# A change to a kernel

A Trainium2 kernel in raw Bass. Each change is traced through the code before it is run; then its result is given, and at the end why.

## The inputs

From the reference program:

~~~python
D_MODEL = 1024
BATCH = 1
SEQ = 512
DEPTH = 1
DEC_BATCH = 8
DEC_SEQ = 4
PAST_LEN = 4096
PAGE_SIZE = 128
CONF_DIM = D_MODEL // 2
CONF_KW = 31
SSM_DINNER = D_MODEL
SSM_HEADDIM = 64
SSM_HEADS = SSM_DINNER // SSM_HEADDIM
SSM_GROUPS = 2
SSM_DSTATE = 128
SSM_KW = 4
SSM_CHUNK = 128
SSM_CONV_DIM = SSM_DINNER + 2 * SSM_GROUPS * SSM_DSTATE
GMLP_DIM = D_MODEL // 2
GMLP_GROUPS = 4
GMLP_CHUNK = 128
D_FF = 2816
FFN_KW = 3
N_BRANCH = 3
EPS = 1e-6
IN_DIM = 2 * CONF_DIM + SSM_DINNER + SSM_CONV_DIM + SSM_HEADS + 2 * GMLP_DIM
kernel_name = "hybrid_conformer_ssd_gmlp_decoder_step"
~~~

The reference program's inputs, by name, type and shape:

~~~text
x_prompt: float32 [1, 512, 1024]
x_sample: float32 [8, 4, 1024]
state_conv_a: float32 [1, 8, 30, 512]
state_ssm: float32 [1, 8, 16, 64, 128]
state_conv_ssm: float32 [1, 8, 3, 1536]
state_conv_ffn: float32 [1, 8, 2, 2816]
norm1_g: float32 [1, 1024]
w_in: float32 [1, 1024, 4624]
w_gate: float32 [1, 1024, 3072]
b_gate: float32 [1, 3072]
conf_conv_w: float32 [1, 31, 512]
conf_conv_b: float32 [1, 512]
conf_ln_g: float32 [1, 512]
conf_ln_b: float32 [1, 512]
conf_w_out: float32 [1, 512, 1024]
ssm_conv_w: float32 [1, 4, 1536]
ssm_conv_b: float32 [1, 1536]
ssm_dt_bias: float32 [1, 16]
ssm_a_log: float32 [1, 16]
ssm_d: float32 [1, 16]
ssm_norm_g: float32 [1, 1024]
ssm_w_out: float32 [1, 1024, 1024]
gmlp_ln_g: float32 [1, 512]
gmlp_ln_b: float32 [1, 512]
gmlp_w_s: float32 [1, 4, 128, 128]
gmlp_b_s: float32 [1, 4, 128]
gmlp_w_out: float32 [1, 512, 1024]
w_o: float32 [1, 1024, 1024]
norm2_g: float32 [1, 1024]
ffn_w_up: float32 [1, 1024, 5632]
ffn_conv_w: float32 [1, 3, 2816]
ffn_conv_b: float32 [1, 2816]
ffn_w_down: float32 [1, 2816, 1024]
final_norm_g: float32 [1024]
~~~

## The kernel

This version passes the check below. Parts that the changes do not touch are left out, as marked.

~~~python
from contextlib import ExitStack
import numpy as np
import concourse.bass as bass
from concourse import mybir
F32 = mybir.dt.float32
F32R = mybir.dt.float32r
ACT = mybir.ActivationFunctionType
ALU = mybir.AluOpType
P = 128
D, SEQ, NB, TS = 1024, 512, 8, 4
SMP = NB * TS
TOK = SEQ + SMP
HALF = TOK // 2
KD = D // P
CONF, CKW = 512, 31
HEADS, HD, STATE, SKW, XBC = 16, 64, 128, 4, 1536
# ... lines 17 to 20 left out
CH = 128
NCH = SEQ // CH
EPS = 1e-6
SLOTS = 4
WARM = (24, 2, 3, 8)
SAMPLES_AFTER = (0, 0, 0, 1, 1, 2, 2, 2)
H0_BUFS = 4
TAPS_A = (7, 7)
TAPS_V = 6
TAPS_U = (3, 5, 5, 2)
# ... lines 31 to 37 stand in the diff
    ("VU", 2, (8, 8, 8, 8), 1),
    ("X", 3, (8, 8, 8, 8), 1),
    ("G2", 4, (8, 4, 8, 4), 1),
    ("G0", 4, (8, 4, 8, 4), 1),
    ("Z", 2, (8, 8, 8, 8), 1),
    ("G1", 4, (8, 8, 8, 8), 1),
# ... lines 44 to 49 left out
class Phase:
    def __init__(self, name, quads, kb, per_block, quad0, pair0):
        self.name, self.quads, self.kb, self.per_block = name, quads, kb, per_block
        self.quad0, self.pair0 = quad0, pair0
        self.pairs_per_quad = 2 // per_block
    def pair(self, i, s):
        if self.per_block == 2:
            return i + self.pair0
        return i * 2 + (self.pair0 + s // 2)
    def acc(self, s):
        return s // 2 if self.per_block == 2 else s % 2
def phases():
    out, q, p = {}, 0, 0
    for name, quads, kb, per_block in PHASES:
        out[name] = Phase(name, quads, kb, per_block, q, p)
# ... lines 65 to 94 left out
def build(nc, ins, outs):
    ph = phases()
    order = [x[0] for x in PHASES]
    with ExitStack() as ctx:
# ... lines 99 to 101 left out
        def sem(name):
            if name not in sems:
                sems[name] = ctx.enter_context(nc.semaphore(name))
            return sems[name]
# ... lines 106 to 111 left out
        xbc = sb("xbc", [P, 12, TOK])
        u_sb = sb("u_sb", [P, 4, TOK])
        mixed = sb("mixed", [P, KD, TOK])
# ... lines 115 to 135 left out
        def carve(tensor, *shapes):
            out, o = [], 0
            for parts, *dims in shapes:
                n = int(np.prod(dims))
                v = tensor[0:parts, o:o + n]
                if len(dims) == 2:
                    v = v.rearrange("p (a b) -> p a b", a=dims[0])
                out.append(v)
                o += n
            assert o <= tensor.shape[1]
            return out
        u_flat = u_sb[:, :, :].rearrange("p j n -> p (j n)")
        ca_flat = ca[:, :, :].rearrange("p j n -> p (j n)")
        v_sb = mixed[:, 0:4]
        (line_a,) = carve(part1, (P, 4, line(CKW)))
        vnat, ws_t, bs, ws_s = carve(part2, (P, 5, CONF), (P, 4, CH), (P, 4, CH), (SMP, 4, SMP))
# ... lines 152 to 158 stand in the diff
        z_s = vnat[:, 0].rearrange("p (a n) -> p a n", n=SMP)[:, 0:KD]
        xdt_s, xw_s, cbm_s = carve(part1, (SMP, D), (SMP, D), (SMP, 2, SMP))
        b_stack, b_alone, xw_stack = carve(branch[:, 12:16].rearrange("p j n -> p (j n)"),
                                           (96, 2 * STATE), (96, 2, 2 * STATE), (96, D))
        ident, tri, ones = consts[:, 0], consts[:, 1], consts[:, 2]
        X_DT, ABS, EXPN, RATIO, RATIO2, POLY, TO_END, DT, ADT, A_CUM, TOTAL, DECAY = range(12)
        def param(name, j):
            if isinstance(j, int):
                return params[:, PARAM_AT[name] + j:PARAM_AT[name] + j + 1]
# ... lines 168 to 173 stand in the diff
        accs = ctx.enter_context(nc.psum_tensor("accs", [P, 2, 2, 512], F32))
        misc = ctx.enter_context(nc.psum_tensor("misc", [P, 4, 512], F32))
        stat = misc[:, 0:2, 0:HALF]
        def acc(a):
            return accs[:, a, :, 0:HALF]
        def halves(ap):
            return ap.rearrange("p (h n) -> p h n", h=2)
# ... lines 181 to 194 left out
        w_landed = [sem(f"w_landed{s}") for s in range(SLOTS)]
        w_hi = [sem(f"w_hi{s}") for s in range(SLOTS)]
        w_lo = [sem(f"w_lo{s}") for s in range(SLOTS)]
        acc_full = [sem(f"acc_full{a}") for a in range(2)]
        acc_free = [sem(f"acc_free{a}") for a in range(2)]
# ... lines 200 to 234 left out
        def head_groups():
            out, h = [], 0
            for n in HEADS_AFTER:
                out.append(range(h, h + n))
                h += n
            assert h == HEADS
            return out
# ... lines 242 to 248 left out
        def act_quad(act, p, i, ahead, evac, between=None):
            for s in range(p.per_block - 1, SLOTS, p.per_block):
                a = p.acc(s)
                act.wait_ge(acc_full[a], p.pair(i, s) + 1)
# ... lines 253 to 261 left out
        def act_phase(act, name, evac, unroll=False, between=None):
            p = ph[name]
            if unroll:
                for i in range(p.quads - 1):
                    act_quad(act, p, i, (p, i + 1), evac, between)
            else:
                loop(act, 0, p.quads - 1, lambda i: act_quad(act, p, i, (p, i + 1), evac, between))
            act_quad(act, p, p.quads - 1, after(p), evac, between)
        def pe_quad(pe, p, i, rhs, ready=None, between=None):
            for s in range(SLOTS):
                a = p.acc(s)
                first, last = s % p.per_block == 0, s % p.per_block == p.per_block - 1
                pe.wait_ge(w_lo[s], i + (p.quad0 + 1))
                if first:
                    wait(pe, acc_free[a], p.pair(i, s))
# ... lines 277 to 284 stand in the diff
                if last:
                    mm.then_inc(acc_full[a], 1)
                if between is not None:
                    between(s)
        def pe_phase(pe, name, rhs, ready=None):
# ... lines 290 to 292 left out
            loop(pe, 0 if ready is None else 1, p.quads, lambda i: pe_quad(pe, p, i, rhs))
        def tokens(half):
            return slice(half * HALF, (half + 1) * HALF)
        def h_rhs(s, k, part, half):
            return h_split[:, k, part, tokens(half)]
# ... lines 298 to 324 left out
        def _(sp):
            for j in range(KD):
                sp.dma_start(xbc[:, j], ins["x"][:, j]).then_inc(sem(f"x_landed{j}"), 16)
# ... lines 328 to 352 left out
            sp.wait_ge(acc_free[1], 4)
# ... lines 354 to 363 left out
            load_phase(sp, "G0")
            sp.wait_ge(sem("chunk_state"), 2 * NCH)
            sp.dma_start(outs["ssm_p"], h_chunk[:, NCH - 1]).then_inc(sem("stored_h"), 16)
            def load_h0(b):
# ... lines 368 to 376 stand in the diff
            for b in range(NB):
                r = b % H0_BUFS
                sp.wait_ge(sem("h0_new"), 2 * (b + 1))
                sp.dma_start(outs["ssm_s"][b], h0[r]).then_inc(sem(f"h0_stored{r}"), 16)
                if b + H0_BUFS < NB:
                    sp.wait_ge(sem(f"h0_stored{r}"), 16)
                    load_h0(b + H0_BUFS)
            load_phase(sp, "G1", first=1)
            for j in range(KD):
                sp.wait_ge(sem("ssm_f32"), j + 1)
                sp.dma_start(xbc[:, j], ins["x"][:, j]).then_inc(sem(f"x_landed{j}"), 16)
# ... lines 388 to 391 left out
            for j in range(KD):
                sp.wait_ge(sem("y_done"), j + 1)
                sp.dma_start(outs["y"][:, j], xbc[:, j]).then_inc(sem("stored_y"), 16)
# ... lines 395 to 402 left out
        def _(pool):
            def pool_phase(name, work):
# ... lines 405 to 411 left out
                loop(pool, 0, p.quads - 1, lambda i: quad(i, (p, i + 1)))
                quad(p.quads - 1, after(p))
# ... lines 414 to 427 left out
            def lo_odd(name, dst):
                for j in range(1, KD, 2):
                    pool.wait_ge(sem(name + "_hi"), j + 1)
                    hi, lo = dst(j)
                    pool.tensor_tensor(lo, norm_block(j), hi.bitcast(F32), ALU.subtract).then_inc(sem(name + "_lo_odd"), 1)
            split_lo(pool, ph["A"], 0, 0)
            split_lo(pool, ph["A"], 0, 1)
            lo_odd("n1", h_parts)
            split_lo(pool, ph["A"], 0, 2)
# ... lines 437 to 455 stand in the diff
                pool.wait_ge(sem("s_off"), b + 1)
                decayed(pool, b, 0).then_inc(sem("h0_decayed"), 1)
            p = ph["Z"]
            for i in range(p.quads):
                for s in range(SLOTS):
                    q, j = (p, i + 1) if i + 1 < p.quads else after(p)
                    split_lo(pool, q, j, s)
                    for b in sample_groups()[4 * i + s]:
# ... lines 464 to 470 stand in the diff
            history(hist_f, 0, 0, FKW, sem("f_conv"), FKW, sem("f_hist"))
            history(hist_f, 1, 1, FKW, sem("f_conv"), FKW, sem("f_hist"))
            def up(name, f0):
                p = ph[name]
                def work(i, r):
                    f = i * 2 + (f0 + r)
                    pool.wait_ge(acc_free[0], p.pair(i, 2 * r) + 1)
# ... lines 478 to 486 left out
        def _(act):
# ... lines 488 to 499 left out
            for j in range(KD):
# ... lines 501 to 503 left out
                act.activation(T(j % 2), xbc[:, j], ACT.Square).then_inc(sem("n1_sq"), 1)
# ... lines 505 to 510 left out
            def evac_a(i, s):
                if s % 2 == 0:
                    wait(act, acc_free[1], 2 * i + s // 2 - 1)
                    act.activation(halves(T(s // 2)), acc(0), ACT.Sigmoid).then_inc(acc_free[0], 1)
            act_phase(act, "A", evac_a, unroll=True)
            def evac_vu(i, s):
                a = s % 2
                act.activation(halves((v_sb if i == 0 else u_sb)[:, s]), acc(a), ACT.Gelu_apprx_tanh)\
                    .then_inc(acc_free[a], 1)
            act_phase(act, "VU", evac_vu, unroll=True)
            def to_line(a, r, k):
                for n, (src, dst) in enumerate(zip(acc_pieces(a), line_pieces(temps[:, r], k))):
                    ins_ = act.activation(dst, src, ACT.Copy)
                ins_.then_inc(acc_free[a], 1)
# ... lines 525 to 530 left out
            def evac_x(i, s):
                b = 4 * i + s
                wait(act, sem("x_conv"), (SKW - 1) * (b - 1))
                if b < 2:
                    act.wait_ge(acc_free[1], 4)
# ... lines 536 to 539 left out
                act.wait_ge(acc_free[s % 2], ph["X"].pair(i, s) + 1)
# ... lines 541 to 545 left out
            def beside_x(i, s):
# ... lines 547 to 555 left out
                if b == 5:
                    act.wait_ge(sem("dt_abs"), 1)
                    act.activation(small[:, EXPN], small[:, ABS], ACT.Exp, scale=-1.0).then_inc(sem("dt_exp"), 1)
                    act.activation(bias_rows[:, 1], bias_rows[:, 1], ACT.Exp).then_inc(sem("dt_exp"), 1)
# ... lines 560 to 575 left out
            def evac_branch(name, g, n0):
                def evac(i, s):
                    j = i * 2 + s // 2
                    if s % 2 == 0:
                        if g == 2:
                            wait(act, acc_free[1], ph["G2"].pair0 + j - 1 if j >= 2 else 0)
                        else:
# ... lines 583 to 589 stand in the diff
            def beside_g2(i, s):
                if (i, s) == (0, 2):
                    act.wait_ge(sem("to_end_arg"), 2)
                    act.activation(small[:, TO_END], small[:, TO_END], ACT.Exp).then_inc(sem("dec_exp"), 1)
                    act.activation(small[:, DECAY, 0:NCH * HEADS], small[:, TOTAL, 0:NCH * HEADS], ACT.Exp)\
# ... lines 595 to 616 left out
            ev = evac_branch("G2", 2, 0)
            for i in range(p.quads):
                act_quad(act, p, i, (p, i + 1) if i + 1 < p.quads else after(p), ev, beside_g2)
            groups = head_groups()
# ... lines 621 to 630 stand in the diff
                act_quad(act, p, i, (p, i + 1) if i + 1 < p.quads else after(p), ev, beside_g0)
            act.wait_ge(sem("merged"), 8)
            def evac_z(i, s):
                b = 4 * i + s
                wait(act, sem("yz"), b - 1)
                act.activation(halves(T(s % 2)), acc(s % 2), ACT.Silu).then_inc(acc_free[s % 2], 1)
            def beside_z(i, s):
# ... lines 638 to 641 left out
                if (i, s) == (0, 2):
                    act.wait_ge(sem("s_diff"), 1)
                    act.activation(temps[0:SMP, 4, 0:512], temps[0:SMP, 4, 0:512], ACT.Exp).then_inc(sem("s_exp"), 1)
                    act.activation(T(5, 512), misc[:, 0], ACT.Exp).then_inc(sem("s_exp"), 1)
# ... lines 646 to 648 left out
            act_phase(act, "Z", evac_z, unroll=True, between=beside_z)
            sqrt_table()
            root("ns", D)
            hi_blocks("ssm", KD, norm_block, lambda j: branch[:, ssm_at(j)[0]])
            ev = evac_branch("G1", 1, 8)
            p = ph["G1"]
            act_quad(act, p, 0, (p, 1), ev)
            loop(act, 1, 3, lambda i: act_quad(act, p, i, (p, i + 1), ev))
            def merged_hi(blocks):
                for j in blocks:
                    act.wait_ge(sem("merged"), 9 + j)
                    act.activation(branch[:, mixed_at(j)[0]], mixed[:, j], ACT.Copy).then_inc(sem("mx_hi"), 1)
# ... lines 661 to 667 left out
            def up(name, f0):
                p = ph[name]
                def quad(i, ahead):
                    for r in range(2):
                        f = i * 2 + (f0 + r)
                        s = 2 * r
                        act.wait_ge(acc_full[0], p.pair(i, s) + 1)
# ... lines 675 to 681 left out
                        act.wait_ge(acc_full[1], p.pair(i, s) + 1)
                        split_hi(act, ahead[0], ahead[1], s + 1)
                        act.wait_ge(acc_free[1], p.pair(i, s) + 1)
# ... lines 685 to 699 left out
        def _(pe):
            def channel_sum(src, done):
                for half in range(2):
                    mm = pe.matmul(misc[:, half, 0:HALF], ones, src[:, tokens(half)], start=True, stop=True)
                mm.then_inc(done, 1)
            groups = [(h * HALF + o, n) for h in range(2) for o, n in ((0, P), (P, P), (HALF - P, HALF - 2 * P))]
            def token_sum(src):
                for c, (t0, _) in enumerate(groups):
                    mm = pe.matmul(misc[:, 3, c:c + 1], src[:, t0:t0 + P], ones[:, 0:1], start=True, stop=True)
                mm.then_inc(sem("rms_sum"), 1)
# ... lines 710 to 712 left out
            def spread_rms(name):
                pe.wait_ge(sem("rms_inverse"), nth(name))
                for c, (t0, n) in enumerate(groups):
                    at = t0 % HALF + P - n
                    mm = pe.matmul(misc[:, c // 3, at:at + n], rms[:, 1, c:c + 1].to_broadcast([P, P]),
                                   ident[:, P - n:P], start=True, stop=True)
                mm.then_inc(sem("rms_spread"), 1)
# ... lines 720 to 746 left out
            def turn_vn():
                pe.wait_ge(sem("vn_done"), 4)
                for c in range(NCH):
                    if c == 2:
                        pe.wait_ge(sem("dt_read"), 1)
                    for j in range(4):
                        mm = pe.transpose(misc[:, c, j * P:(j + 1) * P], v_sb[:, j, c * CH:(c + 1) * CH], ident)
                    mm.then_inc(sem("v_turned"), 1)
            def turn_vn_samples():
                pe.wait_ge(sem("vnat"), 1)
                for j in range(4):
                    mm = pe.transpose(misc[0:SMP, 0, j * P:(j + 1) * P], v_sb[:, j, SEQ:TOK], ident)
                mm.then_inc(sem("v_turned"), 1)
            def mix_tokens(pieces):
                pe.wait_ge(sem("vnat"), NCH + 1)
                pe.wait_ge(sem("ws_masked"), 2)
                for g in pieces:
                    b0 = 2 * (g % 2)
# ... lines 765 to 788 left out
            def turn_xb(c):
# ... lines 790 to 792 left out
                elif c < NCH:
                    pe.wait_ge(sem("xdt"), 2 * c)
                    pe.wait_ge(sem("bnat"), c)
                rows, cols = (P, slice(c * CH, (c + 1) * CH)) if c < NCH else (SMP, slice(SEQ, TOK))
                for j in range(KD):
                    pe.transpose(misc[0:rows, j // 4, (j % 4) * P:(j % 4 + 1) * P], xbc[:, j, cols], ident)
                for g in range(2):
                    mm = pe.transpose(misc[0:rows, 2, g * P:(g + 1) * P], xbc[:, 8 + g, cols], ident)
                mm.then_inc(sem("xb_turned"), 1)
            def chunk_sum(c):
                if c == 0:
                    pe.wait_ge(sem("xdt"), 2 * NCH)
                    pe.wait_ge(sem("bnat"), NCH)
                pe.wait_ge(sem("xw"), c + 1)
                for g in range(2):
                    b0 = 2 * (c % 2) + g
                    if c >= 2:
                        pe.wait_ge(sem("chunk_state"), 2 * (c - 2) + g + 1)
                    pe.matmul(misc[:, b0], bnat[:, c, g * STATE:(g + 1) * STATE], xw[:, c % 2, g * 512:(g + 1) * 512],
                              start=True, stop=True).then_inc(sem("chunk_sum"), 1)
            def cb_products():
                for g in range(2):
                    pe.wait_ge(sem("chunk_state"), 4 + 1 + g)
                    for c in range(NCH):
                        cols = slice(c * CH, (c + 1) * CH)
                        mm = pe.matmul(misc[:, g, cols], xbc[:, 8 + g, cols], xbc[:, 10 + g, cols],
                                       start=True, stop=True)
                    mm.then_inc(sem("cb"), 1)
            def spread(h):
                if h == 0:
                    pe.wait_ge(sem("cbm"), 2)
                if h >= 2:
# ... lines 825 to 846 stand in the diff
                    for n, (wp, xp) in enumerate(((0, 0), (0, 1), (1, 0))):
                        for bank, cols in ((2, slice(0, SEQ)), (1, slice(SEQ, TOK))):
                            mm = pe.matmul(misc[0:HEADS, bank, 0:cols.stop - cols.start], w_dt_split[:, wp, k],
                                           h_split[:, k, xp, cols],
                                           start=(k == 0 and n == 0), stop=(k == KD - 1 and n == 2))
                mm.then_inc(sem("dt_sum"), 1)
# ... lines 853 to 899 left out
            for i in range(p.quads):
                pe_quad(pe, p, i, rhs, in_order("gm_lo", {1: 0}) if i == 0 else None, beside_g2(i))
            heads = head_groups()
            def beside_g0(i):
                def between(s):
                    if i == 0:
                        chunk_sum(s)
                    if (i, s) == (1, 0):
# ... lines 908 to 914 stand in the diff
            p = ph["G0"]
            rhs = merge_rhs(conf_at)
            for i in range(p.quads):
                pe_quad(pe, p, i, rhs, in_order("cf_lo", {1: 0}) if i == 0 else None, beside_g0(i))
            def turn_samples():
                pe.wait_ge(sem("a_exp"), HEADS)
                pe.wait_ge(sem("y_sum"), 8)
                turn_xb(NCH)
                for g in range(2):
                    mm = pe.matmul(misc[0:SMP, 3, g * SMP:(g + 1) * SMP], xbc[:, 8 + g, SEQ:TOK],
                                   xbc[:, 10 + g, SEQ:TOK], start=True, stop=True)
                mm.then_inc(sem("cb"), 1)
            def spread_samples():
                pe.wait_ge(sem("xdt"), 2 * NCH + 2)
                for h in range(HEADS):
                    mm = pe.matmul(misc[:, 0, h * SMP:(h + 1) * SMP], head_of[0:48, h:h + 1].to_broadcast([48, P]),
                                   a_split[0:48, SEQ:TOK], start=True, stop=True)
                mm.then_inc(sem("s_spread"), 1)
            def y_new_tokens():
                pe.wait_ge(sem("s_mix"), 1)
                pe.wait_ge(sem("b_masked"), 1)
                for h in range(HEADS):
                    rows = slice((h % 2) * HD, (h % 2 + 1) * HD)
                    mm = pe.matmul(misc[rows, 2, 256 + (h // 2) * SMP:256 + (h // 2 + 1) * SMP], xdt_s[:, h * HD:(h + 1) * HD],
                                   temps[0:SMP, 4, h * SMP:(h + 1) * SMP], start=True, stop=True)
                mm.then_inc(sem("s_diag"), 1)
            def sample_state(b):
                if b == 0:
                    pe.wait_ge(sem("cbm"), 3)
                    pe.wait_ge(sem("xw_split"), 1)
                pe.wait_ge(sem(f"h0_landed{b % H0_BUFS}"), 16 * (b // H0_BUFS + 1))
                for j in range(KD):
                    g = j // 4
                    mm = pe.matmul(misc[:, 2, j * SMP + TS * b:j * SMP + TS * b + TS],
                                   h0[b % H0_BUFS][:, j * P:(j + 1) * P],
                                   xbc[:, 10 + g, SEQ + TS * b:SEQ + TS * b + TS], start=True, stop=True)
                mm.then_inc(sem("s_off"), 1)
# ... lines 952 to 957 left out
                    pe.matmul(misc[:, sum_bank(b, g)], b_alone[:, b % 2, g * STATE:(g + 1) * STATE],
                              xw_stack[:, g * 512:(g + 1) * 512],
                              start=True, stop=True).then_inc(sem("s_sum"), 1)
            def beside_z(i):
# ... lines 962 to 968 stand in the diff
                        spread_samples()
                    if (i, s) == (0, 3):
                        y_new_tokens()
                    for b in sample_groups()[4 * i + s]:
                        sample_state(b)
                return between
            for i in range(ph["Z"].quads):
                pe_quad(pe, ph["Z"], i, h_rhs, between=beside_z(i))
# ... lines 977 to 983 left out
            pe_quad(pe, ph["G1"], 0, merge_rhs(ssm_at), lo_ready("ssm", (1,)), norm_ssm)
            loop(pe, 1, ph["G1"].quads, lambda i: pe_quad(pe, ph["G1"], i, merge_rhs(ssm_at)))
# ... lines 986 to 1002 left out
        def _(dve):
            chained = [0]
            def link(ins_):
                chained[0] += 1
                ins_.then_inc(sem("dve_chain"), 1)
# ... lines 1008 to 1027 left out
            for j in range(1, KD):
# ... lines 1029 to 1031 left out
                dve.tensor_tensor(T(2), T(0) if j == 1 else T(2), T(j % 2), ALU.add).then_inc(sem("n1_added"), 1)
# ... lines 1033 to 1043 left out
            def lo(name, i, s):
                split_lo(dve, ph[name], i, s)
# ... lines 1046 to 1055 left out
            def conf_taps(n):
                for _ in range(n):
# ... lines 1058 to 1065 left out
                    if t == 0:
                        ins_ = dve.tensor_scalar(dst, src, w, param("conf_b", b), ALU.mult, ALU.add)
                    else:
                        dve.wait_ge(sem("dve_chain"), tap_at[b])
                        ins_ = dve.scalar_tensor_tensor(out=dst, in0=src, scalar=w, in1=dst,
# ... lines 1071 to 1073 left out
                    ins_.then_inc(sem("dve_chain"), 1)
            products = mixed[:, 4:6].rearrange("p r n -> p (r n)")[:, 0:SMP * CKW]\
                .rearrange("p (b t k) -> p b t k", b=NB, t=TS)
            def conf_samples(b):
                ln = samples(line_a[:, b], CKW - 1 + SEQ, CKW)
                w = params[:, PARAM_AT["conf_w"] + b * CKW:PARAM_AT["conf_w"] + (b + 1) * CKW]
                for t in range(TS):
                    ins_ = dve.tensor_tensor(products[:, :, t], ln[:, :, t:t + CKW],
# ... lines 1082 to 1087 left out
                dve.tensor_scalar(new, new, param("conf_b", b), None, ALU.add).then_inc(sem("dve_chain"), 1)
            dve.wait_ge(sem("zeros_a"), 1)
            dve.wait_ge(sem("hist_a_landed"), 64)
            for b in range(4):
                lo_ahead("A", b // 2, 2 * (b % 2))
                conf_taps(TAPS_A[0])
                dve.wait_ge(acc_full[1], b + 1)
                dve.wait_ge(acc_free[0], b + 1)
                for src, sig, dst in zip(acc_pieces(1), [T(b % 2)[:, 0:HALF], T(b % 2)[:, HALF:SEQ],
                                                         T(b % 2)[:, SEQ:].rearrange("p (b t) -> p b t", b=NB)],
                                         line_pieces(line_a[:, b], CKW)):
                    ins_ = dve.tensor_tensor(dst, src, sig, ALU.mult)
                ins_.then_inc(acc_free[1], 1)
                dve.wait_ge(acc_free[1], b + 1)
# ... lines 1102 to 1125 left out
            def four_sum(src, done):
                link(dve.tensor_tensor(T(4), src[:, 0], src[:, 1], ALU.add))
                link(dve.tensor_tensor(T(4), T(4), src[:, 2], ALU.add))
                dve.tensor_tensor(T(4), T(4), src[:, 3], ALU.add).then_inc(done, 1)
            def center(src, name):
                dve.wait_ge(sem(name + "_mean"), 1)
                for j in range(4):
                    ins_ = dve.scalar_tensor_tensor(out=halves(src[:, j]), in0=stat, scalar=-1.0 / CONF,
# ... lines 1134 to 1136 left out
                for j in range(1, 4):
                    link(dve.tensor_tensor(T(5), src[:, j], src[:, j], ALU.mult))
                    ins_ = dve.tensor_tensor(T(4), T(4), T(5), ALU.add)
                    if j < 3:
                        link(ins_)
                ins_.then_inc(sem(name + "_sq"), 1)
# ... lines 1143 to 1188 left out
            def gmlp_mixed(g):
                b0 = 2 * (g % 2)
# ... lines 1191 to 1221 left out
            for s in range(SLOTS):
# ... lines 1223 to 1227 left out
                if s == 0:
                    dve.wait_ge(acc_free[0], 6)
                    dve.wait_ge(acc_free[1], 6)
# ... lines 1231 to 1261 left out
            def merge_first(j):
                p = ph["G2"]
                dve.wait_ge(acc_free[0], p.pair0 + j + 1)
                dve.wait_ge(acc_full[1], p.pair0 + j + 1)
# ... lines 1266 to 1268 left out
                dve.tensor_tensor(halves(mixed[:, j]), acc(1), halves(T(j % 2)), ALU.mult).then_inc(acc_free[1], 1)
# ... lines 1270 to 1305 left out
            def x_times_dt(c):
                rows = P if c < NCH else SMP
                dve.wait_ge(sem("xb_turned"), c + 1)
                for r in range(2):
                    dst = (xdt[:, c] if c < NCH else xdt_s)[:, r * 512:(r + 1) * 512]
                    dve.tensor_tensor(dst.rearrange("p (h d) -> p h d", h=8),
                                      misc[0:rows, r].rearrange("p (h d) -> p h d", h=8),
                                      small[0:rows, DT, c * HEADS + 8 * r:c * HEADS + 8 * r + 8].unsqueeze(2)
                                      .to_broadcast([rows, 8, HD]), ALU.mult).then_inc(sem("xdt"), 1)
            def x_to_end(c):
                dve.wait_ge(sem("xdt"), 2 * (c + 1))
                if 2 <= c < NCH:
                    dve.wait_ge(sem("chunk_sum"), 2 * (c - 1))
                rows, dst, src = (P, xw[:, c % 2], xdt[:, c]) if c < NCH else (SMP, xw_s, xdt_s)
                dve.tensor_tensor(dst.rearrange("p (h d) -> p h d", h=HEADS), src.rearrange("p (h d) -> p h d", h=HEADS),
                                  small[0:rows, TO_END, c * HEADS:(c + 1) * HEADS].unsqueeze(2)
                                  .to_broadcast([rows, HEADS, HD]), ALU.mult).then_inc(sem("xw"), 1)
            def chunk_state(c):
                for g in range(2):
                    cols = slice(g * 512, (g + 1) * 512)
                    bank = misc[:, 2 * (c % 2) + g]
                    dve.wait_ge(sem("chunk_sum"), 2 * c + g + 1)
                    if c == 0:
                        dve.tensor_copy(h_chunk[:, 0, cols], bank).then_inc(sem("chunk_state"), 1)
# ... lines 1330 to 1332 left out
                    link(dve.tensor_tensor(T(4 + g, 512).rearrange("p (h d) -> p h d", h=8),
                                           h_chunk[:, c - 1, cols].rearrange("p (h d) -> p h d", h=8),
                                           dec.unsqueeze(2).to_broadcast([P, 8, HD]), ALU.mult))
                    dve.tensor_tensor(h_chunk[:, c, cols], T(4 + g, 512), bank, ALU.add).then_inc(sem("chunk_state"), 1)
            dve.wait_ge(sem("dec_exp"), 2)
            for c in range(NCH):
                g2_slot(3, c)
# ... lines 1340 to 1349 stand in the diff
                                  misc[:, g].rearrange("p (c i) -> p c i", c=NCH),
                                  tri.unsqueeze(1).to_broadcast([P, NCH, CH]), ALU.mult).then_inc(sem("cbm"), 1)
# ... lines 1352 to 1385 stand in the diff
                link(dve.tensor_tensor(y, y, T(b % 2, SEQ), ALU.mult))
                dve.tensor_copy(z_s[:, b], temps[:, b % 2, SEQ:TOK]).then_inc(sem("yz"), 1)
                if b:
                    link(dve.tensor_tensor(T(3, SEQ), y, y, ALU.mult))
                    link(dve.tensor_tensor(T(2, SEQ), T(2, SEQ), T(3, SEQ), ALU.add))
# ... lines 1391 to 1395 left out
            def sample_decays():
# ... lines 1397 to 1404 left out
                for g in range(2):
                    half = mixs[:, g * 256:(g + 1) * 256].rearrange("p (h i) -> p h i", h=8)
                    ins_ = dve.tensor_tensor(half, half, cbm_s[:, g].unsqueeze(1).to_broadcast([SMP, 8, SMP]), ALU.mult)
                ins_.then_inc(sem("s_mix"), 1)
            def new_state(b):
# ... lines 1410 to 1417 left out
                for g in range(2):
# ... lines 1419 to 1421 left out
                    dve.tensor_tensor(hv, hv, misc[:, sum_bank(b, g)], ALU.add).then_inc(sem("h0_new"), 1)
            for k in range(KD):
                y_times_z(k)
                if k == 1:
# ... lines 1426 to 1428 left out
                    dve.tensor_tensor(cbm_s, misc[0:SMP, 3, 0:2 * SMP].rearrange("p (g i) -> p g i", g=2),
                                      mask_s[:, 0].unsqueeze(1).to_broadcast([SMP, 2, SMP]), ALU.mult)\
                        .then_inc(sem("cbm"), 1)
                    dve.wait_ge(sem("cbm"), 3)
# ... lines 1433 to 1447 left out
            for r in range(2):
                rows = slice(r * HD, (r + 1) * HD)
                ins_ = dve.tensor_tensor(ys[rows].rearrange("p (j i) -> p j i", j=KD),
# ... lines 1451 to 1455 left out
            for j in range(KD):
                ins_ = dve.scalar_tensor_tensor(out=xbc[:, j, SEQ:TOK], in0=xbc[:, j, SEQ:TOK],
# ... lines 1458 to 1463 left out
            for n in (4, 2, 1):
                dst = ys[:, 0:n * SMP] if n > 1 else temps[:, 2, SEQ:TOK]
                ins_ = dve.tensor_tensor(dst, ys[:, 0:n * SMP], ys[:, n * SMP:2 * n * SMP], ALU.add)
                if n > 1:
                    link(ins_)
            ins_.then_inc(sem("yz_sq"), 1)
            def sum_squares(j, last, done):
                dst = T(5) if j == 0 else T(4)
                link(dve.tensor_tensor(dst, xbc[:, j], xbc[:, j], ALU.mult))
                if j:
                    ins_ = dve.tensor_tensor(T(5), T(5), T(4), ALU.add)
                    if last:
                        ins_.then_inc(done, 1)
# ... lines 1477 to 1486 left out
            for j in range(KD):
                a = j % 2
                dve.wait_ge(sem(f"x_landed{j}"), 32)
                dve.wait_ge(acc_full[a], p.pair0 + j // 2 + 1)
                dve.tensor_tensor(halves(xbc[:, j]), acc(a), halves(xbc[:, j]), ALU.add).then_inc(acc_free[a], 1)
                dve.wait_ge(acc_free[a], p.pair0 + j // 2 + 1)
# ... lines 1493 to 1496 left out
            def up(name, f0):
                p = ph[name]
                def quad(i):
                    for r in range(2):
                        f = i * 2 + (f0 + r)
                        pair = p.pair(i, 2 * r)
                        dve.wait_ge(acc_free[0], pair + 1)
# ... lines 1504 to 1514 left out
                        dve.wait_ge(acc_full[1], pair + 1)
                        prod = T(4 + r)
                        for src, sil, dst in zip(acc_pieces(1), conv_pieces(temps[:, 2 + r], FKW),
                                                 [prod[:, 0:HALF], prod[:, HALF:SEQ],
                                                  prod[:, SEQ:TOK].rearrange("p (b t) -> p b t", b=NB)]):
                            ins_ = dve.tensor_tensor(dst, src, sil, ALU.mult)
                        ins_.then_inc(acc_free[1], 1)
# ... lines 1522 to 1525 left out
            def down(name, squares):
                p = ph[name]
                for j in range(KD):
                    a = j % 2
                    dve.wait_ge(acc_full[a], p.pair0 + j // 2 + 1)
                    dve.tensor_tensor(halves(xbc[:, j]), acc(a), halves(xbc[:, j]), ALU.add).then_inc(acc_free[a], 1)
                    if squares:
                        dve.wait_ge(acc_free[a], p.pair0 + j // 2 + 1)
# ... lines 1534 to 1544 left out
def tiles(w, rows=None):
# ... lines 1546 to 1551 left out
def kernel(**inputs):
# ... lines 1553 to 1567 left out
    cols = {
# ... lines 1569 to 1616 left out
    def rows(t):
# ... lines 1618 to 1632 left out
~~~

## The check

Each version is built for the chip and then run in the instruction-level simulator with its race detector on. The run must end, and the outputs must be finite and agree with the reference within bounds. A version can fail by a data race, a semaphore race, a deadlock, NaN or inf, wrong values, a read of memory that it has not written, or a refusal by the build. The simulator fills memory that was never written with NaN and refuses most reads of bytes that still belong to an earlier tile.

## Change 1, to the kernel above

~~~diff
--- before.py
+++ after.py
@@ -31,7 +31,7 @@
 TAPS_X = (5, 4, 5, 2, 3, 2, 2, 3, 3, 3, 1, 0)
 TAPS_G2 = 3
 GMLP_LOADS = 2 + NB
-HEADS_AFTER = (0, 0, 0, 0, 0, 1, 1, 2, 1, 2, 1, 2, 2, 1, 2, 1)
+HEADS_AFTER = (0, 0, 0, 0, 0, 2, 0, 2, 2, 2, 0, 2, 2, 2, 0, 2)
 ELEM = KD * P
 PHASES = [
     ("A", 2, (8, 8, 8, 8), 1),
@@ -152,7 +152,8 @@
         (h_chunk,) = carve(part0, (P, NCH, D))
         (xdt,) = carve(part2, (P, NCH, D))
         bnat, cbm = carve(ca_flat, (P, NCH, 2 * STATE), (P, 2, SEQ))
-        (c_dec,) = carve(ca_flat, (P, 2, SEQ))
+        c_dec = [half[:, r] for half in (carve(ca_flat, (P, 2, SEQ))[0], carve(u_flat[:, D:2 * D], (P, 2, SEQ))[0])
+                 for r in range(2)]
         (xw,) = carve(u_flat, (P, 2, D))
         h0 = [half[:, r] for half in (carve(u_flat, (P, 2, D))[0], carve(ca_flat, (P, 2, D))[0])
               for r in range(2)]
@@ -168,6 +169,8 @@
             return params[:, bass.ds(j + PARAM_AT[name], 1)]
         def T(r, n=TOK):
             return temps[:, r, 0:n]
+        def head_decay(h):
+            return T(2 + h % 4, SEQ)
         dt_rows = temps[0:HEADS, 5, 0:TOK]
         def norm_block(j):
             return T((4, 5, 2, 3)[j % 4])
@@ -277,8 +280,8 @@
                 for k in range(p.kb[s]):
                     if ready is not None:
                         ready(s, k)
-                    for n, (wp, xp) in enumerate(((0, 0), (0, 1), (1, 0))):
-                        for half in range(2):
+                    for half in range(2):
+                        for n, (wp, xp) in enumerate(((0, 0), (0, 1), (1, 0))):
                             mm = pe.matmul(accs[:, a, half, 0:HALF], w_split[:, s, wp, k * P:(k + 1) * P],
                                            rhs(s, k, xp, half), start=(first and k == 0 and n == 0),
                                            stop=(last and k == p.kb[s] - 1 and n == 2))
@@ -368,9 +371,9 @@
                 sp.dma_start(h0[b % H0_BUFS], ins["state_ssm"][b]).then_inc(sem(f"h0_landed{b % H0_BUFS}"), 16)
             sp.wait_ge(sem("chunk_sum"), 2 * NCH)
             load_h0(0)
-            load_h0(1)
             load_phase(sp, "Z")
             sp.wait_ge(sem("y_head"), HEADS)
+            load_h0(1)
             load_h0(2)
             load_h0(3)
             load_quad(sp, ph["G1"], 0)
@@ -437,19 +440,18 @@
             split_lo(pool, ph["A"], 0, 3)
             pool.wait_ge(acc_free[1], 4)
             pool.memset(temps[:, 0:2, 0:SKW - 1], 0.0).then_inc(sem("zeros_x"), 1)
-            def merge(name, n0):
+            def merge(name):
                 p = ph[name]
                 def work(i, r):
                     j = i * 2 + r
                     pool.wait_ge(acc_free[0], p.pair(i, 2 * r) + 1)
                     pool.wait_ge(acc_free[1], p.pair(i, 2 * r) + 1)
                     pool.tensor_tensor(T(2), T(r), T(2), ALU.mult).then_inc(sem("gated"), 1)
-                    pool.wait_ge(sem("gated"), j + (n0 + 1))
+                    pool.wait_ge(sem("gated"), j + 1)
                     pool.tensor_tensor(pick(mixed, j), pick(mixed, j), T(2), ALU.add).then_inc(sem("merged"), 1)
                 pool_phase(name, work)
             for s in range(SLOTS):
                 split_lo(pool, ph["G0"], 0, s)
-            merge("G0", 0)
             def decay_states(b):
                 if b == 0:
                     pool.wait_ge(sem("s_exp"), 2)
@@ -464,7 +466,7 @@
                         decay_states(b)
             pool.wait_ge(sem("stored_h"), 16)
             lo_odd("ssm", parts_of(ssm_at))
-            merge("G1", 8)
+            merge("G1")
             pool_phase("WO", nothing)
             lo_odd("n2", h_parts)
             pool.memset(temps[:, 0:2, 0:FKW - 1], 0.0).then_inc(sem("zeros_f"), 1)
@@ -583,7 +585,7 @@
                             wait(act, sem("merged"), j + (n0 - 1))
                         act.activation(halves(T(s // 2)), acc(0), ACT.Sigmoid,
                                        bias=param("b_gate", i * 2 + (8 * g + s // 2))).then_inc(acc_free[0], 1)
-                    elif g != 2:
+                    elif g == 1:
                         wait(act, sem("merged"), j + n0)
                         act.activation(halves(T(2)), acc(1), ACT.Copy).then_inc(acc_free[1], 1)
                 return evac
@@ -621,10 +623,10 @@
             def beside_g0(i, s):
                 for h in groups[4 * i + s]:
                     act.wait_ge(sem("diff"), h + 1)
-                    act.activation(T(4 + h % 2, SEQ), T(4 + h % 2, SEQ), ACT.Exp).then_inc(sem("pair_decay"), 1)
-                    if h >= 2:
-                        act.wait_ge(sem("y_head"), h - 1)
-                    act.activation(c_dec[:, h % 2], misc[:, h % 2], ACT.Exp).then_inc(sem("a_exp"), 1)
+                    act.activation(head_decay(h), head_decay(h), ACT.Exp).then_inc(sem("pair_decay"), 1)
+                    if h >= 4:
+                        act.wait_ge(sem("y_head"), h - 3)
+                    act.activation(c_dec[h % 4], misc[:, h % 2], ACT.Exp).then_inc(sem("a_exp"), 1)
             ev = evac_branch("G0", 0, 0)
             p = ph["G0"]
             for i in range(p.quads):
@@ -825,22 +827,27 @@
                     pe.wait_ge(sem("a_exp"), h - 1)
                 pe.matmul(misc[:, h % 2], head_of[0:48, h:h + 1].to_broadcast([48, P]), a_split[0:48, 0:SEQ],
                           start=True, stop=True).then_inc(sem("a_spread"), 1)
-            def y_head(h):
-                b0, rows = 2 + (h // 2) % 2, slice((h % 2) * HD, (h % 2 + 1) * HD)
-                if h == 0:
+            def y_pair(h0):
+                b0, pair = 2 + (h0 // 2) % 2, (h0, h0 + 1)
+                if h0 == 0:
                     pe.wait_ge(sem("chunk_state"), 2 * NCH)
-                if h % 2 == 0 and h >= 4:
-                    pe.wait_ge(sem("y_sum"), h // 2 - 1)
-                pe.wait_ge(sem("mix_head"), h + 1)
-                pe.wait_ge(sem("c_decayed"), h + 1)
+                if h0 >= 4:
+                    pe.wait_ge(sem("y_sum"), h0 // 2 - 1)
+                pe.wait_ge(sem("mix_head"), h0 + 2)
+                pe.wait_ge(sem("c_decayed"), h0 + 2)
                 for c in range(NCH):
                     cols = slice(c * CH, (c + 1) * CH)
-                    mm = pe.matmul(misc[rows, b0, cols], xdt[:, c, h * HD:(h + 1) * HD], T(4 + h % 2, SEQ)[:, cols],
-                                   start=True, stop=(c == 0))
+                    for h in pair:
+                        rows = slice((h % 2) * HD, (h % 2 + 1) * HD)
+                        mm = pe.matmul(misc[rows, b0, cols], xdt[:, c, h * HD:(h + 1) * HD],
+                                       head_decay(h)[:, cols], start=True, stop=(c == 0))
                     if c:
-                        mm = pe.matmul(misc[rows, b0, cols], h_chunk[:, c - 1, h * HD:(h + 1) * HD],
-                                       c_dec[:, h % 2, cols], start=False, stop=True)
-                mm.then_inc(sem("y_head"), 1)
+                        for h in pair:
+                            rows = slice((h % 2) * HD, (h % 2 + 1) * HD)
+                            mm = pe.matmul(misc[rows, b0, cols], h_chunk[:, c - 1, h * HD:(h + 1) * HD],
+                                           c_dec[h % 4][:, cols], start=False, stop=True)
+                            if c == NCH - 1:
+                                mm.then_inc(sem("y_head"), 1)
             def project_dt():
                 pe.wait_ge(sem("dt_w"), 1)
                 for k in range(KD):
@@ -908,7 +915,8 @@
                         cb_products()
                     k = 4 * i + s
                     for h in heads[k - 1] if k else ():
-                        y_head(h)
+                        if h % 2 == 0:
+                            y_pair(h)
                     for h in heads[k]:
                         spread(h)
                 return between
@@ -962,7 +970,8 @@
                 def between(s):
                     if (i, s) == (0, 0):
                         for h in heads[-1]:
-                            y_head(h)
+                            if h % 2 == 0:
+                                y_pair(h)
                     if (i, s) == (0, 1):
                         turn_samples()
                     if (i, s) == (0, 2):
@@ -1340,10 +1349,23 @@
                 x_times_dt(c)
                 if c < 2:
                     x_to_end(c)
+            def merge_second(j):
+                p = ph["G0"]
+                dve.wait_ge(acc_free[0], p.pair0 + j + 1)
+                dve.wait_ge(acc_full[1], p.pair0 + j + 1)
+                dve.tensor_tensor(halves(T(j % 2)), acc(1), halves(T(j % 2)), ALU.mult).then_inc(acc_free[1], 1)
+                dve.wait_ge(acc_free[1], p.pair0 + j + 1)
+                dve.tensor_tensor(mixed[:, j], mixed[:, j], T(j % 2), ALU.add).then_inc(sem("merged"), 1)
+            def g0_slot(k):
+                i, s = divmod(k, SLOTS)
+                if s % 2:
+                    merge_second(2 * i + s // 2)
+                lo(*(("G0", i + 1) if i + 1 < ph["G0"].quads else ("Z", 0)), s)
             for c in range(NCH):
                 chunk_state(c)
                 if c < 2:
                     x_to_end(c + 2)
+                g0_slot(c)
             for g in range(2):
                 dve.wait_ge(sem("cb"), g + 1)
                 dve.tensor_tensor(cbm[:, g].rearrange("p (c i) -> p c i", c=NCH),
@@ -1352,34 +1374,40 @@
             dve.wait_ge(sem("cbm"), 2)
             def diffs(h):
                 dve.wait_ge(sem("a_spread"), h + 1)
-                if h >= 2:
-                    dve.wait_ge(sem("y_head"), h - 1)
+                if h >= 4:
+                    dve.wait_ge(sem("y_head"), h - 3)
                 for c in range(NCH):
                     cols = slice(c * CH, (c + 1) * CH)
-                    ins_ = dve.tensor_scalar(T(4 + h % 2, SEQ)[:, cols], misc[:, h % 2, cols],
+                    ins_ = dve.tensor_scalar(head_decay(h)[:, cols], misc[:, h % 2, cols],
                                              small[:, A_CUM, c * HEADS + h:c * HEADS + h + 1], 0.0,
                                              ALU.subtract, ALU.min)
                 ins_.then_inc(sem("diff"), 1)
+            def mix_head(h):
+                dve.wait_ge(sem("pair_decay"), h + 1)
+                dve.tensor_tensor(head_decay(h), head_decay(h), cbm[:, h // 8], ALU.mult).then_inc(sem("mix_head"), 1)
+                dve.wait_ge(sem("a_exp"), h + 1)
+                dve.tensor_tensor(c_dec[h % 4], c_dec[h % 4], xbc[:, 10 + h // 8, 0:SEQ], ALU.mult)\
+                    .then_inc(sem("c_decayed"), 1)
             def y_sum(j):
                 dve.wait_ge(sem("y_head"), 2 * j + 2)
                 dve.scalar_tensor_tensor(out=xbc[:, j, 0:SEQ], in0=xbc[:, j, 0:SEQ], scalar=param("ssm_d", j),
                                          in1=misc[:, 2 + j % 2], op0=ALU.mult, op1=ALU.add)\
                     .then_inc(sem("y_sum"), 1)
-            before = ()
-            for group in [g for g in head_groups() if len(g)] + [()]:
-                for h in before:
-                    if h % 2:
-                        y_sum(h // 2)
-                for h in group:
+            def heads_after(k):
+                if k:
+                    for h in head_groups()[k - 1]:
+                        if h % 2:
+                            y_sum(h // 2)
+                for h in head_groups()[k]:
                     diffs(h)
-                for h in group:
-                    dve.wait_ge(sem("pair_decay"), h + 1)
-                    dve.tensor_tensor(T(4 + h % 2, SEQ), T(4 + h % 2, SEQ), cbm[:, h // 8], ALU.mult)\
-                        .then_inc(sem("mix_head"), 1)
-                    dve.wait_ge(sem("a_exp"), h + 1)
-                    dve.tensor_tensor(c_dec[:, h % 2], c_dec[:, h % 2], xbc[:, 10 + h // 8, 0:SEQ], ALU.mult)\
-                        .then_inc(sem("c_decayed"), 1)
-                before = group
+                g0_slot(k)
+                for h in head_groups()[k]:
+                    mix_head(h)
+            for k in range(4, 4 * SLOTS):
+                heads_after(k)
+            for h in head_groups()[-1]:
+                if h % 2:
+                    y_sum(h // 2)
             def y_times_z(b):
                 y = xbc[:, b, 0:SEQ]
                 dve.wait_ge(acc_free[b % 2], ph["Z"].pair0 + b // 2 + 1)
~~~

### Trace

1. The diff in order.
   - HEADS_AFTER puts the heads in pairs.
   - c_dec becomes four buffers, two in ca_flat and two in u_flat[D:2D].
   - head_decay(h) is T(2 + h % 4).
   - The pe_quad loops over `half` and `n` are swapped.
   - load_h0(1) moves after `y_head` reaches HEADS.
   - Pool loses merge("G0"), and `gated` now counts from 1 in G1.
   - ACT copies acc(1) to T(2) only for g == 1, and beside_g0 uses four buffers.
   - y_head becomes y_pair, with the two heads interleaved on PSUM banks misc 2/3.
   - DVE gains merge_second and g0_slot, and its head loop becomes heads_after.

2. pe_quad. `accs` is [P, 2, 2, 512] fp32, so each (a, half) is its own 2 KiB bank. Each half still gets start at k=0, n=0 and stop at the last k, n=2. The final `mm` is half 1, n=2, and matmuls complete in program order, so `acc_full` still covers both halves. Closed.

3. y_pair and the written-bits. Can the odd head's start=True clear the even head's bits before its second matmul? Even heads write partitions 0-63 and odd heads 64-127. The Trainium skill's PSUM page says the clear covers the bank times the written quadrants, here 0-1 against 2-3. Within one head, columns c get start, then start=False, before that head's next start. Later starts leave the data of finished columns alone. The two column tiles share a bank on disjoint quadrants and the row tile is the same, which that page allows. The interleaving holds.

4. HEADS_AFTER sums to 16, with pairs at k = 5, 7, 8, 9, 11, 12, 13, 15. Every group starts on an even head, so `h % 2 == 0` gives y_pair(0, 2, ..., 14). The last pair is issued in beside_z(0). The two increments per pair sit on the c=3 matmuls, so `y_head` reaches 16.

5. c_dec memory. ca_flat[0:1024] was the old c_dec. u_flat[D:2D] holds 1024 floats, which is (2, 512) exactly, and u_flat has 2176. It overlaps xw[:, 1] and h0[1].
   - Does ACT write c_dec[2] while chunk_sum(3) still reads xw[:, 1]? ACT waits `diff` 3. DVE issues diffs only after chunk_state(3), which waits `chunk_sum` 8. Ordered.
   - h0[1] now loads after `y_head` 16, when PE has read every c_dec.
   - h0[0] occupies u_flat[0:D] only, clear of the new halves.

6. Does moving load_h0(1) starve Z? SP runs load_phase("Z"), then waits for y_head 16, which needs only PE's slot (0,0) of Z and y_pair(14). The first user of h0[1] is sample_state(1) in slot 4. load_h0(2) already sat behind the same wait. The body of load_phase is left out; the visible split waits need Z's quad 0 consumed, with sample_state(0) in slot 3 using h0[0], loaded earlier. No cycle appears.

7. head_decay slots. Heads 0..3 take T(2), T(3), T(4), T(5). T(2) lost its G0 users, since the Pool merge and the ACT copy for g=0 are gone. T(4) and T(5) serve chunk_state, which finishes before any diffs. Reuse at h=4 waits `y_head` ≥ 1, posted on head 0's last matmul; h=5 waits 2. ACT's c_dec write waits h-3 likewise. After the heads, y_sum(7) waits y_head 16 before y_times_z writes T(2) and T(3). Earlier X-phase users of T(2) and T(3) are partly left out; nothing printed touches them in G0.

8. merge_second(j). Sigmoid j writes T(j % 2) after `merged` ≥ j-1, which covers merge_second(j-2). For j=0 and j=1 the previous reader is merge_first(6) or merge_first(7). PE's acc(1) wait for the following pair precedes the relevant acc_full[0], so ACT is ordered behind that reader. The multiply reads acc(1) after acc_full[1] and then increments acc_free[1]. DVE waits on that increment before the add, which closes its own read-after-write. mixed[:, j] came from merge_first on DVE, covered by a larger acc_free[1] value.

9. Semaphores whose incrementer changes. In G0, acc_free[1] comes only from DVE; in Z it comes from ACT, after `act.wait_ge(sem("merged"), 8)`. `merged` is 8 from DVE, then 8 from Pool in G1, where Pool waits on ACT's G1 acc_free, itself behind merged 8. w_lo passes from Pool (G0 quad 0) to DVE (G0 1..3, Z 0) to Pool (Z 1). Each new quad's hi split follows acc_full of the previous one, which followed the w_lo wait. No competing increments remain.

10. Weight splits. g0_slot(0..15) issues lo for G0 quads 1, 2, 3 and Z quad 0, slots 0..3. Those are exactly Pool's removed ones. Pool still does G0 quad 0 and resumes at Z quad 1. The removed merge waits guarded only T and mixed.

11. Deadlock, first trips.
   - PE slot 0 runs chunk_sum(0), DVE runs chunk_state(0), x_to_end(2), then lo(G0,1,0), which needs ACT slot 0.
   - PE slot 1 runs chunk_sum(1); DVE runs chunk_state(1), x_to_end(3), merge_second(0).
   - PE slot 3 needs that merge through acc_free[1]. Its chunk_sum(3) needs xw 4 and chunk_state(1); both come earlier on DVE.
   - chunk_state(3) then proceeds, and merge_second(1) needs PE slot 3, which is done.

12. Deadlock, middle and end.
   - k=5: PE slot 5 then spread(0), spread(1). DVE: diffs, merge_second(2), lo, then mix_head. ACT's exps need only the diffs, which precede g0_slot.
   - k=8: PE runs y_pair(2), then spread(4), which waits a_exp 3. DVE runs y_sum(1), then diffs(4), with y_head 1 already posted.
   - k=9: y_pair(4) reuses bank 2 after y_sum ≥ 1, done at k=6.
   - k=15: merge_second(7) and lo(Z,0,3) precede mix_head(14) and mix_head(15). ACT then passes merged 8, PE passes Z slot 0 and runs y_pair(14), and y_sum(7) follows. Nothing waits forward.

13. Bank conflicts. spread(h) waits a_exp of h-2, and ACT waits that head's diff, so misc 0/1 has one user at a time. y_pair(0) waits chunk_state 8 before banks 2 and 3. y_sum reads one bank while PE writes the other.

14. Legality: the new DVE multiply has one PSUM input, and Pool gets no PSUM operand. y_pair's parameter `h0` shadows the list only inside that function.

15. Weighing: no fault followed from any step. The riskiest new access is c_dec[2..3] laid over xw[:, 1] and h0[1]; it is closed by the `chunk_sum` wait in chunk_state before diffs, and by `sp.wait_ge(sem("y_head"), HEADS)` ahead of load_h0(1). The remaining doubt is the left-out lines on T(2), T(3) and load_phase. The forecast is a pass.

Verdict before the run: it passes the check (chance of passing: 83 in 100).

### Result

The version passed the check.

## Why change 1 passed

A near version deadlocked:

~~~text
DeadlockException: Deadlock detected!
simulate(): machine quiescent with 15 timeline(s) still parked — deadlock:
  Core 0: PL waits for an instruction of its own.
  The program has branches, so an instruction said to be still to come may never run.
  Core 0: PL is stuck at I-9632 (FusedRegOps, just before kernel.py:451): gated (Sem163) is 1 and must be >= 9. PL I-737 (TensorTensor, kernel.p
~~~

From that version to this one:

~~~diff
--- before.py
+++ after.py
@@ -441,5 +441,5 @@
             pool.wait_ge(acc_free[1], 4)
             pool.memset(temps[:, 0:2, 0:SKW - 1], 0.0).then_inc(sem("zeros_x"), 1)
-            def merge(name, n0):
+            def merge(name):
                 p = ph[name]
                 def work(i, r):
@@ -448,5 +448,5 @@
                     pool.wait_ge(acc_free[1], p.pair(i, 2 * r) + 1)
                     pool.tensor_tensor(T(2), T(r), T(2), ALU.mult).then_inc(sem("gated"), 1)
-                    pool.wait_ge(sem("gated"), j + (n0 + 1))
+                    pool.wait_ge(sem("gated"), j + 1)
                     pool.tensor_tensor(pick(mixed, j), pick(mixed, j), T(2), ALU.add).then_inc(sem("merged"), 1)
                 pool_phase(name, work)
@@ -467,5 +467,5 @@
             pool.wait_ge(sem("stored_h"), 16)
             lo_odd("ssm", parts_of(ssm_at))
-            merge("G1", 8)
+            merge("G1")
             pool_phase("WO", nothing)
             lo_odd("n2", h_parts)
~~~

The version holds because Pool's count of its own products was rebased with the removal of `merge("G0", 0)`. Only the line `pool.tensor_tensor(T(2), T(r), T(2), ALU.mult).then_inc(sem("gated"), 1)` in `merge` is shown raising `gated`. In the old kernel G0 raised it eight times, so G1's first wait, `j + (n0 + 1)` with j=0 and n0=8, was 9. G0's products now run in `merge_second` on DVE, which raises `merged` but not `gated`. G1 therefore starts from 0, and `pool.wait_ge(sem("gated"), j + 1)` asks for 1 at j=0 and 8 at j=7, exactly what the preceding product supplies.

The near version removed the G0 call but kept `merge("G1", 8)`. Its message gives the arithmetic: `gated` is 1 and must be >= 9. Pool posted one product and then waited for eight increments whose code was gone, with the remaining ones behind its own wait: "PL waits for an instruction of its own".

`merged` needs no rebasing. `merge_second` posts its first eight, so ACT's `evac_branch("G1", 1, 8)` and `9 + j` stay correct. The deciding rule comes from the code: a `wait_ge` threshold must not exceed the increments that can still be issued before it.

On a chip. No chip run of this version is shown, and a pass in the simulator leaves that open.

The trace in hindsight. The forecast was right. Steps 4 to 13 supported it by tracing head pairs, buffer reuse and the order of waits, and their recounted values stand. The place where the near version broke was hardly tested: step 1 notes that "`gated` now counts from 1 in G1", and step 9 follows acc_free, `merged` and w_lo but never counts `gated`, whose first G1 wait is 1 after one product. The risk that step 15 ranks highest, c_dec over xw and h0, is truly closed, but it is not what the near run exposed. Step 6 on load_phase, steps 9 and 10 on the weight splits and step 7 on earlier T(2) users lean partly on left-out lines; the pass settles those doubts for the simulator only.

To carry over. When a block that raises a semaphore moves to another engine, recount every later absolute wait on each semaphore it raised: here `gated` lost eight increments and its waits had to drop by eight, while `merged` kept its eight from the new engine.
